# A change to a kernel

A Trainium2 kernel in raw Bass. Each change is traced through the code before it is run; then its result is given, and at the end why.

## The inputs

From the reference program:

~~~python
D_MODEL = 1024
BATCH = 1
SEQ = 256
DEPTH = 1
CHUNK = 64
N_MEM = 256
HEAD_DIM = 64
D_MIX = D_MODEL
FOX_HEADS = D_MIX // 2 // HEAD_DIM
CHK_HEADS = D_MIX // 2 // HEAD_DIM
D_FOX = FOX_HEADS * HEAD_DIM
D_CHK = CHK_HEADS * HEAD_DIM
LEFT_CHUNKS = 8
BAND = (LEFT_CHUNKS + 1) * CHUNK
MAX_REL = 128
N_REL = 2 * MAX_REL + 1
Q_BLOCK = 128
MEM_HEADS = 4
MEM_HEAD_DIM = D_MODEL // MEM_HEADS
D_FF = 4 * D_MODEL
EPS = 1e-6
D_IN = 3 * D_FOX + FOX_HEADS + 3 * D_CHK
GDN_HEAD_K = 128
GDN_HEAD_V = 128
GDN_HEADS = D_MODEL // GDN_HEAD_V
GDN_CONV = 4
GDN_CHUNK = 64
GDN_QK_DIM = GDN_HEADS * GDN_HEAD_K
GDN_V_DIM = GDN_HEADS * GDN_HEAD_V
GDN_CONV_DIM = 2 * GDN_QK_DIM + GDN_V_DIM
ATT_HEAD_DIM = 128
ATT_HEADS = D_MODEL // ATT_HEAD_DIM
ATT_KV_HEADS = 2
ATT_Q_DIM = ATT_HEADS * ATT_HEAD_DIM
ATT_KV_DIM = ATT_KV_HEADS * ATT_HEAD_DIM
IDX_HEADS = 8
IDX_DIM = 64
TOPK_MAX = 256
ROPE_THETA = 500000.0
ROPE_FRACTION = 4
D_FF_2 = 4 * D_MODEL
_drawn_inputs = setup_inputs
def setup_inputs(seed=0):
    out = dict(first_inputs(seed))
    for name, value in second_inputs(seed + 1).items():
        if name != "x":
            out[name + "_2"] = value
    return out
def setup_inputs(seed=0):
    import zlib
    import numpy as np
    out = dict(_drawn_inputs(seed))
    spreads = {}
    factors = {'norm_mix_g_2': 6.238,
     'gdn_norm_g_2': 8.0,
     'q_norm_g_2': 23.12,
     'k_norm_g_2': 22.991,
     'norm_mlp_g_2': 15.334}
    for name, (base, spread) in spreads.items():
        noise = np.random.default_rng([zlib.crc32(name.encode()), seed]).standard_normal(out[name].shape)
        drawn = base * np.exp(spread * noise) if base else spread * noise
        out[name] = __import__('jax').numpy.asarray(drawn.astype(out[name].dtype))
    for name, factor in factors.items():
        out[name] = (out[name] * factor).astype(out[name].dtype)
    return out
~~~

## The kernel

This version passes the check below. Parts that the changes do not touch are left out, as marked.

~~~python
from contextlib import ExitStack
import numpy as np
import concourse.bass as bass
from concourse import mybir
F32 = mybir.dt.float32
F32R = mybir.dt.float32r
ALU = mybir.AluOpType
ACT = mybir.ActivationFunctionType
AX_X = mybir.AxisListType.X
P = 128
S = 256
NT = S // P
# ... lines 13 to 34 left out
BLOCK, FIRST = 32, 5
# ... lines 36 to 81 left out
def weight_units(w):
    units, of = [], {}
# ... lines 84 to 97 left out
        of[tag] = of.get(tag, []) + ids
# ... lines 99 to 120 left out
    group("ga", "A", "w_in_2", O_GA, D)
    group("gb", "A", "w_in_2", O_GB, D)
    group("out2", "A", "w_out_2", 0, D)
# ... lines 124 to 126 left out
    bank, uses = 0, [0] * 4
# ... lines 128 to 142 left out
    def wait(self, eng, sem, k=1):
# ... lines 144 to 146 left out
def build_program(nc, w, consts, small, rel, out):
    units, of = weight_units(w)
    NU = len(units)
    ctx = ExitStack()
    with ctx:
# ... lines 152 to 266 left out
        blk_a = sb("blk_a", [P, BLOCK, BLOCK], at=e2)
        e2.close()
        blk_u = junk[:].rearrange("p (k j) -> p k j", j=BLOCK)
# ... lines 270 to 317 left out
        back_mm, back_copied, dt_mm, dt_add, dt_done, kdec_done, ap_mm, ap_done = [sem(n) for n in (
            "back_mm", "back_copied", "dt_mm", "dt_add", "dt_done", "kdec_done", "ap_mm", "ap_done")]
        blk_zero, blk_out, blk_in, blk_done, blk_back, a_done, pa_done, pa_mm = [sem(n) for n in (
            "blk_zero", "blk_out", "blk_in", "blk_done", "blk_back", "a_done", "p_part_done", "p_part_mm")]
        um_in = [sem("um_in0"), sem("um_in1")]
# ... lines 323 to 359 left out
        def unit_mm(pe, u, hi, lo, fresh=None, parts=range(4)):
# ... lines 361 to 367 left out
            if q["before"] is not None and parts[0] == 0:
# ... lines 369 to 372 left out
            if q["form"] == "A":
                for kk in parts:
# ... lines 375 to 384 left out
            else:
                for part in parts:
# ... lines 387 to 396 left out
            if parts[-1] == 3:
# ... lines 398 to 430 left out
        def tile_mm(pe, u, t, hi, lo, fresh=None, parts=range(4)):
# ... lines 432 to 434 left out
            for kk in parts:
# ... lines 436 to 740 left out
        PAIRS = [of[tag][j] for tag, j in (("out", -2), ("mq", 0), ("mo", -2), ("ff1", 0), ("ff2", -2), ("akv", 0), ("out2", -2),
# ... lines 742 to 901 left out
        def hidden_act(act, tag):
            for j in range(16 + 2):
                if j in (4, 6):
# ... lines 905 to 907 left out
                    else:
                        for g in range(2):
                            wait_added(act, "out2", g, t)
# ... lines 911 to 1014 left out
        def both(ap, n=NT):
# ... lines 1016 to 1061 left out
        def rope(dve, v, t, parts):
            n = parts[0][2][0].shape[-1]
            heads = parts[-1][1]
            tmp = [rope_t[:, j, 0:heads * n].rearrange("p (h d) -> p h d", h=heads) for j in range(4)]
            for j, o in enumerate((0, n, n, 0)):
                for a, b, tables in parts:
# ... lines 1068 to 1254 left out
        def gate_act(act, tag, j):
            u = of[tag][j]
            act.wait_ge(unit_done, u + 1)
            base = {"z": 0, "ga": 4, "gb": 8}[tag] + (j // 2) * 2
            for t in range(NT):
                n = base + t
                if tag == "gb" or j > 1 and tag == "ga":
                    wait_read(act, u - 2)
                cs = slice((j // 2) * 512, (j // 2 + 1) * 512)
                act.activation(zg[:, t, cs] if tag == "z" else tanh_g[:, n % 2, :], acc[units[u]["banks"][t]][:], ACT.Tanh, scale=0.5).then_inc(gate_tanh, 1)
        def gate_dve(dve, tag, j):
# ... lines 1266 to 1268 left out
            base = {"z": 0, "ga": 4, "gb": 8}[tag] + 2 * g
            for t in range(NT):
# ... lines 1271 to 1275 left out
                elif tag == "ga":
# ... lines 1277 to 1361 left out
            for hh in range(4):
                ts = slice(n * P, (n + 1) * P)
                i = pe.matmul(aux[b][:, hh * P:(hh + 1) * P], sel_l[0:40, 4 * g + hh, ts], sel_r[0:40, ts], start=True, stop=True)
            i.then_inc(dt_mm, 1)
        def dt_dve(dve, b):
            n, g = b // 2, b % 2
            dve.wait_ge(dt_mm, b + 1)
            dve.tensor_tensor(DT[:, n, 4 * g:4 * g + 4, :], aux[b][:].rearrange("p (h s) -> p h s", h=4),
                              both(cst[:, C_DMASK:C_DMASK + P], 4), ALU.add).then_inc(dt_add, 1)
        def dt_act(act, b):
            n, g = b // 2, b % 2
            act.wait_ge(dt_add, b + 1)
            v = DT[:, n, 4 * g:4 * g + 4, :]
            act.activation(v, v, ACT.Exp).then_inc(dt_done, 1)
        def kdec_dve(dve):
            dve.wait_ge(dt_done, 2)
            dve.tensor_tensor(kdec[:], khat[:, 0], DT[:, 0, :, P - 1:P].broadcast_to([P, GH, GD]), ALU.mult).then_inc(kdec_done, 1)
            dve.wait_ge(kdec_done, 1)
        def ap_pe(pe, k, b):
            n, g = b // 2, b % 2
            pe.wait_ge(back_copied, 8 + 4 * k)
            for hh in range(4):
                h = 4 * g + hh
                i = pe.matmul(aux[b][:, hh * P:(hh + 1) * P], khT[:, n, h, :], kbqT[:, n, k, h, :], start=True, stop=True)
            i.then_inc((ap_mm, pa_mm)[k], 1)
        def ap_dve(dve, k, b):
            n, g = b // 2, b % 2
            dve.wait_ge((ap_mm, pa_mm)[k], b + 1)
            dve.wait_ge(dt_done, b + 1)
            hs = slice(4 * g, 4 * g + 4)
            dve.tensor_tensor(APT[:, k, n, hs, :], four(aux[b]), DT[:, n, hs, :], ALU.mult).then_inc((a_done, pa_done)[k], 1)
        def level(l):
            return both(cst[:, C_LEVEL + l * P:C_LEVEL + (l + 1) * P], 4)
        FREE = (0, 1) if units[of["gb"][2]]["banks"][0] else (2, 3)
        T_BANK = (aux[2], acc[FREE[0]])
        U_BANK = (aux[3], acc[FREE[1]])
        R_BANK = tuple(acc[(b + 2) % 4] for b in FREE)
        NLEV = LEVELS - FIRST
        def bt_event(n, l, g):
            return 2 * (NLEV * n + l - FIRST) + g + 1
        t_event = bt_event
        def y_event(n, l, g):
            return 2 * ((NLEV + 1) * n + l - FIRST + 1) + g + 1
        def u_event(n, l, g):
            return 2 * (NLEV * n + l - FIRST - 1) + g + 1
        PITCH = BLOCK * (P + 1)
        blk_dram = [nc.dram_tensor(name, (NT, GH, P // BLOCK, PITCH), F32, kind="Internal").ap() for name in ("blk_a_dram", "blk_u_dram")]
        def rows_dram(d, n):
            return d[n].rearrange("h b q -> h (b q)")[:, 0:P * P].rearrange("h (r c) -> r h c", c=P)
        def diagonal_dram(d):
            return d.rearrange("n h b q -> (n h b) q")[:, 0:BLOCK * P].rearrange("p (i c) -> p i c", c=P)[:, :, 0:BLOCK]
        def blocks_zero_sp(sp):
            sp.wait_ge(cst_in, 16)
            flat = blk_dram[1].rearrange("n h b q -> (n h b q)").rearrange("(p k f) -> p k f", p=P, k=16)
            sp.dma_start(flat, cst[:, C_ZERO:C_ZERO + P + 1].unsqueeze(1).broadcast_to([P, 16, P + 1])).then_inc(blk_zero, 16)
        def blocks_in_sp(sp):
            for n in range(NT):
                sp.wait_ge(a_done, 2 * (n + 1))
                sp.dma_start(rows_dram(blk_dram[0], n), APT[:, 0, n]).then_inc(blk_out, 16)
            sp.wait_ge(blk_out, 16 * NT)
            sp.wait_ge(back_mm, 12)
            for half in range(2):
                sp.dma_start(blk_a[half * HALF:(half + 1) * HALF], diagonal_dram(blk_dram[0])).then_inc(blk_in, 16)
        def blocks_out_sp(sp):
            sp.wait_ge(blk_zero, 16)
            sp.wait_ge(blk_done, 1)
            for half in range(2):
# ... lines 1429 to 1455 stand in the diff
                        pool.wait_ge(y_mm, y_event(n, l - 1, g))
                    pool.tensor_tensor(Bt[:, g], APT[:, 0, n, 4 * g:4 * g + 4, :], level(l), ALU.mult).then_inc(bt_done, 1)
        def inv_first_pe(pe, n):
            for g in range(2):
                pe.wait_ge(um_in[n], 16)
                for hh in range(4):
                    i = pe.transpose(aux[g][:, hh * P:(hh + 1) * P], Um[n][:, g, hh, :], ident())
                i.then_inc(y_mm, 1)
        def inv_tr_pe(pe, n, l, g):
            pe.wait_ge(t_done, t_event(n, l - 1, g))
            for hh in range(4):
                i = pe.transpose(U_BANK[g][:, hh * P:(hh + 1) * P], Tm[:, g, hh, :], ident())
            i.then_inc(ut_mm, 1)
        def inv_pe(pe, n, between):
            for l in range(FIRST, LEVELS):
                for g in range(2):
                    pe.wait_ge(bt_done, bt_event(n, l, g))
                    if l == FIRST:
                        pe.wait_ge(y_copied, y_event(n, l - 1, g))
                    else:
                        pe.wait_ge(t_done, t_event(n, l - 1, g))
                    for hh in range(4):
                        i = pe.matmul(aux[g][:, hh * P:(hh + 1) * P], Bt[:, g, hh, :], Tm[:, g, hh, :], start=True, stop=True)
                    i.then_inc(y_mm, 1)
                    if l > FIRST:
                        inv_tr_pe(pe, n, l, g)
                between(2 * (l - FIRST))
                for g in range(2):
                    pe.wait_ge(y_copied, y_event(n, l, g))
                    if l > FIRST:
                        pe.wait_ge(u_copied, u_event(n, l, g))
                    if n == 0 and l == FIRST and g:
                        for b, count in released(of["gb"][1]):
                            pe.wait_ge(acc_free[b], count)
                    for hh in range(4):
                        i = pe.matmul(T_BANK[g][:, hh * P:(hh + 1) * P], Um[n][:, g, hh, :], Yb[:, g, hh, :], start=True, stop=True)
                    i.then_inc(ty_mm, 1)
                between(2 * (l - FIRST) + 1)
        def inv_act_u(act, n, l, g):
            act.wait_ge(ut_mm, u_event(n, l, g))
            act.activation(Um[n][:, g], four(U_BANK[g]), ACT.Copy).then_inc(u_copied, 1)
        def inv_act(act, n, after):
            for l in range(FIRST - 1, LEVELS):
                for g in range(2):
                    act.wait_ge(y_mm, y_event(n, l, g))
                    dst = Tm if l < FIRST else Yb
                    act.activation(dst[:, g], four(aux[g]), ACT.Copy).then_inc(y_copied, 1)
                    if l > FIRST:
                        inv_act_u(act, n, l, g)
                after(l)
        def inv_dve(dve, n, after):
            for l in range(FIRST, LEVELS):
                for g in range(2):
                    dve.wait_ge(ty_mm, t_event(n, l, g))
                    dve.tensor_tensor(Tm[:, g], Tm[:, g], four(T_BANK[g]), ALU.subtract).then_inc(t_done, 1)
                after(l)
        def heads(pe, bank, g, f):
            for hh in range(4):
                a, b = f(4 * g + hh, hh)
                i = pe.matmul(bank[:, hh * P:(hh + 1) * P], a, b, start=True, stop=True)
            return i
        def res_pe(pe, k):
            for g in range(2):
                if k == 0:
                    pe.wait_ge(u_copied, u_event(0, LEVELS, g))
                    heads(pe, R_BANK[g], g, lambda h, hh: (Um[0][:, g, hh, :], vb[:, 0, h, :])).then_inc(r_mm, 1)
                if k == 1:
                    pe.wait_ge(r_copied, g + 1)
                    heads(pe, R_BANK[g], g, lambda h, hh: (APT[:, 1, 0, h, :], vnew[:, h, :])).then_inc(r_mm, 1)
                if k == 2:
                    pe.wait_ge(kdec_done, 1)
                    pe.wait_ge(r_copied, 2 + g + 1)
                    heads(pe, R_BANK[g], g, lambda h, hh: (kdec[:, h, :], vnew[:, h, :])).then_inc(r_mm, 1)
                if k == 3:
# ... lines 1530 to 1574 left out
                act.wait_ge(r_copied, 2 + g + 1)
            else:
                act.wait_ge(o_done, g + 1)
            if 8 * n + 4 * g:
                act.wait_ge(o_ss, 8 * n + 4 * g)
            for hh in range(4):
                c = 52 + 8 * n + 4 * g + hh
                act.activation(junk[:, hh * P:(hh + 1) * P], vb[:, n, 4 * g + hh, :], ACT.Square,
                               accum_out=hsum[:, c:c + 1]).then_inc(o_ss, 1)
        def merge_pool(pool, n, g):
            c = 52 + 8 * n + 4 * g
            pool.wait_ge(o_ss, 8 * n + 4 * (g + 1))
            pool.tensor_scalar(hsum[:, c:c + 4], hsum[:, c:c + 4], 1.0 / GD, EPS, ALU.mult, ALU.add)
            pool.drain()
            pool.tensor_tensor(hrms[:, c:c + 4], hsum[:, c:c + 4], half[:, 0:4], ALU.pow).then_inc(o_rms, 1)
        def merge_dve(dve, n, g):
            dve.wait_ge(o_rms, 2 * n + g + 1)
            dve.drain()
            for hh in range(4):
                h = 4 * g + hh
                o, c = vb[:, n, h, :], 52 + 8 * n + h
                dve.scalar_tensor_tensor(o, o, hrms[:, c:c + 1], zg[:, n, h * GD:(h + 1) * GD], ALU.mult, ALU.mult)
            dve.drain()
            cs = slice(g * 512, (g + 1) * 512)
            dve.scalar_tensor_tensor(xn[:, n, cs], xn[:, n, cs], 0.5, vb[:, n, 4 * g:4 * g + 4, :].rearrange("p h d -> p (h d)"),
                                     ALU.mult, ALU.add).then_inc(merged_done, 1)
        def plain_add(dve, tag, g, tiles=range(NT)):
            for t in tiles:
                wait_piece(dve, tag, g, t)
                b, cs = units[half_unit(tag, g)]["banks"][t], slice(g * 512, (g + 1) * 512)
                if tag == "down":
                    dve.wait_ge(r2_done, NT + t + 1)
                    dve.scalar_tensor_tensor(x[:, t, cs], acc[b][:], r2_col("mlp2", t), x[:, t, cs], ALU.mult, ALU.add).then_inc(acc_free[b], 1)
                else:
                    dve.tensor_tensor(x[:, t, cs], x[:, t, cs], acc[b][:], ALU.add).then_inc(acc_free[b], 1)
        def wait_added(eng, tag, g, t):
            b, n = released(of[tag][(g + 1) * len(of[tag]) // 2 - 1])[t]
            eng.wait_ge(acc_free[b], n)
        GATES = [("z", j) for j in range(4)] + [("ga", j) for j in range(4)] + [("gb", j) for j in range(4)]
        def gate_pair(q):
            return GATES[q - 1] if q >= 6 and q % 2 == 0 else None
        TOPK_UNITS = [("qkv", 0), ("qkv", 1), ("z", 0), ("z", 1), ("qkv", 2), ("qkv", 3), ("z", 2), ("z", 3)]
        def dsa_parts(i):
            return [(4 + q // 4, q % 4) for q in range(3 * i, 3 * i + 3) if q < 6 * 4]
        block = ctx.enter_context(nc.Block())
        @block.sync
        def _(sp):
            xr = w["x"][0].rearrange("(t p) d -> p t d", p=P)
            for t in range(NT):
                sp.dma_start(x[:, t, :], xr[:, t, :]).then_inc(x_in, 16)
            sp.dma_start(cst[:, 0:P], consts[:, 0:P]).then_inc(id_in, 16)
            sp.dma_start(sm[:, 0:V_NARROW], small[:, 0:V_NARROW]).then_inc(gain_in, 16)
            gpos = {of["fk"][0]: ("g_mix_post", 0), of["mo"][0]: ("g_mem_post", 4), of["ff2"][0]: ("g_ff_post", 8)}
            for u in range(NU):
                if u == 2:
                    sp.dma_start(sm[:, V_NARROW:], small[:, V_NARROW:]).then_inc(small_in, 16)
                    sp.dma_start(cst[:, P:], consts[:, P:]).then_inc(cst_in, 16)
                if u == 3:
                    sp.dma_start(mem[:], w["mem"][0].rearrange("(t p) d -> p t d", p=P)).then_inc(mem_in, 16)
                if u == 5:
                    sp.dma_start(relb[:], rel).then_inc(rel_in, 16)
                if u in gpos:
                    name, n = gpos[u]
                    if n:
                        sp.wait_ge(x_done, n)
                    sp.dma_start(gpost[:], w[name].broadcast_to([P, D])).then_inc(gpost_in, 16)
                if u == of["ff2"][0]:
# ... lines 1642 to 1647 stand in the diff
                dst = w_raw[u % RAW_SLOTS][:].rearrange("p (c n) -> p c n", c=units[u]["src"].shape[1])
                sp.dma_start(dst, units[u]["src"]).then_inc(w_loaded[u % RAW_SLOTS], 16)
            for g in range(2):
                for t in range(NT):
                    wait_added(sp, "down", g, t)
                    cs = slice(g * 512, (g + 1) * 512)
                    sp.dma_start(out[t * P:(t + 1) * P, cs], x[:, t, cs]).then_inc(stored, 16)
            sp.wait_ge(stored, 16 * 2 * NT)
        @block.gpsimd
        def _(pool):
            pool.wait_ge(set_done, 1)
            for n in ("mix", "mem"):
                for t in range(NT):
                    rstd_pool(pool, n, t)
            pool.wait_ge(gate_ct, 1)
            pool.wait_ge(cst_in, 16)
            pool.tensor_tensor(sel_l[0:8], sel_r[0:8, :].unsqueeze(1).broadcast_to([8, 8, S]),
                               cst[0:8, C_SEL:C_SEL + 8].unsqueeze(2).broadcast_to([8, 8, S]), ALU.mult).then_inc(sel_done, 1)
            rstd_y_pool(pool, 0, (0, 1))
            rstd_y_pool(pool, 1, (0,))
            rstd_y_pool(pool, 1, (1,))
            for post, pre in (("p_out", "mpre"), ("p_mo", "ff"), ("p_ff2", "mix2")):
                for t in range(NT):
                    rstd_pool(pool, post, t)
                    if pre == "mix2":
                        rstd_pool(pool, pre, t)
                if pre != "mix2":
                    for t in range(NT):
                        {"mpre": rstd_pool, "ff": r2_pool}[pre](pool, pre, t)
            gates2_pool(pool)
            conv_pool(pool, 0)
            conv_pool(pool, 1)
            aqk_pool(pool)
            for j in range(2, 10):
                conv_pool(pool, j)
            tok_rms_pool(pool, 0)
            conv_pool(pool, 10)
            conv_pool(pool, 11)
            tok_rms_pool(pool, 1)
            for n in range(NT):
                inv_pool(pool, n)
            for g in range(2):
                merge_pool(pool, 0, g)
            merge_pool(pool, 1, 0)
            merge_pool(pool, 1, 1)
            for t in range(NT):
                r2_pool(pool, "mlp2", t)
        @block.scalar
        def _(act):
            def x_piece(g, t):
                if g == 0:
                    act.wait_ge(x_in, 16 * NT)
            nt_act_stats(act, "mix", x, x_piece)
            for q in range(4):
                unit_hi(act, 0, q)
            act.wait_ge(gain_in, 16)
            nt_act(act, "mix", h_hi)
            for u in range(1, AHEAD):
                unit_hi(act, u)
            act_group(act, "fq")
            act.wait_ge(small_in, 16)
            act.activation(ws_hi[:], ws_raw, ACT.Copy).then_inc(ws_hi_done, 1)
            act_group(act, "fk")
            narrow_act(act, 8)
            act_unit(act, "fv", 0)
            act_unit(act, "fv", 1)
            advance_hi(act, of["cq"][0])
# ... lines 1715 to 1770 left out
            turn_act(act, "ff2", "p_ff2", "mix2", h_hi)
            act_unit(act, "akv", 0)
            act_unit(act, "akv", 1)
            narrow_act(act, 88)
            act_unit(act, "iq", 0)
            act_unit(act, "iq", 1)
            ik_act(act)
            act_unit(act, "aq", 0)
            gates2_act(act)
            idx_tr_act(act)
            act_unit(act, "aq", 1)
            gates2_act_eg(act)
            def between(j):
                if j % 2:
                    advance_hi(act, of["aq"][2 + j // 8], j // 2 % 4)
            idx_scores(act, "act", between)
            evacuate(act, "aq", 3)
            for k, (tag, j) in enumerate(TOPK_UNITS):
                advance_hi(act, of[tag][j])
                if k < 2:
                    aqk_act_squares(act, k)
                if k in (2, 3, 6, 7):
                    qkv_act_tanh(act, k - 2 if k < 4 else k - 4)
                if k == 4:
                    aqk_act_scale(act)
                if tag == "qkv":
                    qkv_act_in(act, j)
                elif j % 2:
                    gate_act(act, tag, j)
                if k == 5:
                    aqk_act(act)
            def between(i):
                for j, q in dsa_parts(i):
                    advance_hi(act, of["qkv"][j], q)
                    if j > 4 and q == 0:
                        qkv_act_in(act, j - 1)
                    if j > 5 and q == 2:
                        qkv_act_tanh(act, j - 2)
            attention_act(act, DSA, I_DSA, between)
            qkv_act_in(act, 9)
            qkv_act_tanh(act, 8)
            def gate_tick(q):
                advance_hi(act, of[GATES[q][0]][GATES[q][1]])
                if gate_pair(q):
                    gate_act(act, *gate_pair(q))
            for b in range(3):
                tok_act(act, b)
            advance_hi(act, of["qkv"][10])
            qkv_act_tanh(act, 9)
            for b in range(3, 6):
                tok_act(act, b)
            advance_hi(act, of["qkv"][11])
            qkv_act_in(act, 10)
            for b in range(6, 8):
                tok_act(act, b)
            gate_tick(4)
            qkv_act_in(act, 11)
            qkv_act_tanh(act, 10)
            gate_tick(5)
            qkv_act_tanh(act, 11)
            gate_tick(6)
            for b in range(4):
                dt_act(act, b)
            act.wait_ge(qkv_done, 12)
            for b in range(8, 12):
                tok_act(act, b)
            for b in range(12):
# ... lines 1838 to 1847 stand in the diff
                if l < FIRST:
                    res_act(act, 0)
                if l == FIRST:
                    res_act(act, 1)
                    res_act(act, 2)
                if l == FIRST + 1:
                    for g in range(2):
                        merge_act(act, 0, g)
                if l == LEVELS - 1:
                    advance_hi(act, of["out2"][0])
            inv_act(act, 1, after)
            quad_act(act, aux[0], 0, 0)
            for g in range(2):
                inv_act_u(act, 1, LEVELS, g)
            quad_act(act, aux[1], 0, 1)
            vnew_act(act)
            for g in range(2):
                merge_act(act, 1, g)
            for g in range(2):
                quad_act(act, aux[g], 1, g)
            for q in range(4):
                advance_hi(act, of["out2"][1], q)
            advance_hi(act, of["out2"][2])
            for q in (0, 1):
                advance_hi(act, of["out2"][-1], q)
            for g in range(2):
                gain_act(act, "mlp2", 0, g)
            for q in (2, 3):
                advance_hi(act, of["out2"][-1], q)
            for g in range(2):
                gain_act(act, "mlp2", 1, g)
            hidden_act(act, "up")
            for u in of["down"]:
                advance_hi(act, u)
        @block.vector
        def _(dve):
            dve.memset(minus1[:], -1.0)
            dve.memset(half[:], -0.5).then_inc(set_done, 1)
            dve.memset(sel_a[:], 1.0)
            dve.memset(sel_r[:], 1.0)
            dve.wait_ge(id_in, 16)
            nt_dve_scale(dve, "mix", x, xn)
            for j in range(2):
                for q in (2 * j, 2 * j + 1):
                    unit_lo(dve, 0, q)
                nt_dve(dve, "mix", h_hi, h_lo, (2 * j, 2 * j + 1))
            for u in range(1, AHEAD):
                unit_lo(dve, u)
            for u in of["fq"]:
                advance_lo(dve, u)
            dve.wait_ge(ws_hi_done, 1)
            dve.tensor_tensor(ws_lo[:], ws_raw, ws_hi[:].bitcast(F32), ALU.subtract).then_inc(ws_lo_done, 1)
            for tag in ("fk", "fv"):
                for u in of[tag]:
                    advance_lo(dve, u)
            N.wait(dve, narrow_done)
            v8 = [gate8[:, j, :].rearrange("p (t h) -> p t h", t=NT) for j in range(5)]
            dve.tensor_tensor(v8[0], aux[1][:, 0:16].rearrange("p (t h) -> p t h", t=NT),
                              bc8[:, 0, :].unsqueeze(1).broadcast_to([P, NT, 8]), ALU.add)
            dve.drain()
            dve.scalar_tensor_tensor(v8[1], v8[0], -1.0, v8[0], ALU.mult, ALU.min).then_inc(gate_v, 1)
            advance_lo(dve, of["cq"][0])
            dve.wait_ge(gate_a, 2)
            dve.scalar_tensor_tensor(v8[4], v8[0], 0.0, v8[3], ALU.min, ALU.subtract).then_inc(gate_v, 1)
            dve.wait_ge(rel_in, 16)
            dve.memset(relb[0:CHUNK, :, 3 * CHUNK:4 * CHUNK], NEG).then_inc(rel_done, 1)
            advance_lo(dve, of["cq"][1])
# ... lines 1915 to 1961 left out
            advance_lo(dve, of["akv"][1])
            advance_lo(dve, of["iq"][0])
            gates2_dve_in(dve)
            advance_lo(dve, of["iq"][1])
            idx_rope_dve(dve)
            advance_lo(dve, of["aq"][0])
            gates2_dve(dve)
            advance_lo(dve, of["aq"][1])
            gates2_dve_sum(dve)
            def between(j):
                if j % 2 == 0 and j or j == NT * IH - 1:
                    q = (j - 1) // 2
                    advance_lo(dve, of["aq"][2 + q // 4], q % 4)
            idx_scores(dve, "dve", between)
            def tick(k):
                tag, j = TOPK_UNITS[k]
                advance_lo(dve, of[tag][j])
                if k in (1, 2, 5, 6):
                    conv_dve(dve, TOPK_UNITS[k - 1][1])
                if k in (3, 4, 7):
                    qkv_dve(dve, TOPK_UNITS[k - 3][1])
                if k == 4:
                    gate_dve(dve, "z", 1)
                if k == 3:
                    aqk_dve(dve)
            topk_dve(dve, tick)
            def between(i):
                if i == 0:
                    gate_dve(dve, "z", 3)
                    qkv_dve(dve, 3)
                for j, q in dsa_parts(i - 1) if i else []:
                    advance_lo(dve, of["qkv"][j], q)
                    if j > 4 and q == 1:
                        conv_dve(dve, j - 1)
                    if j > 5 and q == 3:
                        qkv_dve(dve, j - 2)
            attention_dve(dve, DSA, I_DSA, between)
            conv_dve(dve, 9)
            qkv_dve(dve, 8)
            def gate_tick(q):
                advance_lo(dve, of[GATES[q][0]][GATES[q][1]])
                if gate_pair(q):
                    gate_dve(dve, *gate_pair(q))
            for b in range(3):
                tok_dve(dve, b)
            advance_lo(dve, of["qkv"][10])
            qkv_dve(dve, 9)
            for b in range(3, 6):
                tok_dve(dve, b)
            advance_lo(dve, of["qkv"][11])
            conv_dve(dve, 10)
            for b in range(6, 8):
                tok_dve(dve, b)
            gate_tick(4)
            conv_dve(dve, 11)
            qkv_dve(dve, 10)
            gate_tick(5)
            qkv_dve(dve, 11)
            for k in range(4):
                tok_scale_dve(dve, k)
            for b in range(4):
                dt_dve(dve, b)
            gate_tick(6)
            for k in range(4, 8):
                tok_scale_dve(dve, k)
            kdec_dve(dve)
            gate_tick(7)
# ... lines 2029 to 2039 stand in the diff
            def after(l):
                if l == FIRST:
                    rhs_dve(dve)
                if l == FIRST + 1:
                    qs_dve(dve)
                    merge_dve(dve, 0, 0)
                if l == LEVELS - 1:
                    merge_dve(dve, 0, 1)
                    advance_lo(dve, of["out2"][0])
            inv_dve(dve, 1, after)
            for g in range(2):
                quad_dve(dve, aux[g], 0, g)
            o_dve(dve)
            for g in range(2):
                merge_dve(dve, 1, g)
            for g in range(2):
                quad_dve(dve, aux[g], 1, g)
            for q in range(4):
                advance_lo(dve, of["out2"][1], q)
            plain_add(dve, "out2", 0)
            advance_lo(dve, of["out2"][2])
            plain_add(dve, "out2", 1, [0])
            for q in (0, 1):
                advance_lo(dve, of["out2"][-1], q)
            for g in range(2):
                gain_dve(dve, "mlp2", 0, g)
            plain_add(dve, "out2", 1, [1])
            for q in (2, 3):
                advance_lo(dve, of["out2"][-1], q)
            for g in range(2):
                gain_dve(dve, "mlp2", 1, g)
            hidden_dve(dve, "up")
            for u in of["down"][:-1]:
                advance_lo(dve, u)
            plain_add(dve, "down", 0)
            advance_lo(dve, of["down"][-1])
            plain_add(dve, "down", 1)
        @block.tensor
        def _(pe):
            normed = [0]
            def nt(n, src):
                nt_pe(pe, n, src)
                normed[0] += KC
            def mm(tag, *js, hi=h_hi, lo=h_lo, fresh=False, parts=range(4)):
                for j in js or range(len(of[tag])):
                    first = fresh and j < (2 if units[of[tag][j]]["form"] == "A" else 1)
                    unit_mm(pe, of[tag][j], hi, lo, normed[0] - KC if first else None, parts)
            def hidden_mm(tag):
                for j in range(len(of[tag]) - 2):
                    if j < len(of[tag]) // 2:
                        pe.wait_ge(hid_lo_done, HB["ff1" if tag == "ff2" else "up"] + 2 * j + 2)
                    mm(tag, j, hi=hid_hi, lo=hid_lo)
                pair_mm(pe, of[tag][-2], hid_hi, hid_lo)
            def head_mm(tag):
                pair_mm(pe, of[tag][0], h_hi, h_lo, normed[0], lambda t: nt_tile_pe(pe, xn, t))
                normed[0] += NT * KC
            def x_tile(tag, t):
                for g in range(2):
                    if tag in TURN:
                        pe.wait_ge(x_done, 2 * NT * TURN[tag] + 2 * t + g + 1)
                    else:
                        wait_added(pe, tag, g, t)
                    quad_pe(pe, tile_bank(t, g), x, t, g)
            def hidden_head(tag):
                pair_mm(pe, of[tag][0], h_hi, h_lo, normed[0],
                        within=lambda t: x_tile({"ff1": "mo", "up": "out2"}[tag], 1) if t == 0 else None)
                normed[0] += NT * KC
                mm(tag, 2)
                hid_tr_pe(pe, tag)
                mm(tag, *range(3, len(of[tag])))
# ... lines 2110 to 2112 left out
            mm("fq", fresh=True)
            mm("fk")
            pe.wait_ge(ws_lo_done, 1)
            narrow_mm(pe, 0, 8)
            mm("fv", 0)
            narrow_tr(pe, 8)
            mm("fv", 1)
            mm("cq")
            mm("ck", 0)
# ... lines 2122 to 2125 left out
            mm("ck", 1)
# ... lines 2127 to 2129 left out
            mm("cv", 0)
            pe.wait_ge(nt_lo, normed[0])
            pe.wait_ge(sel_done, 1)
            fb_pe(pe, lambda j: mm("cv", 1, parts=[j]))
            def between(p):
                if p == 2:
                    wait_copied(pe, "cv")
                for tag, j, q in fox_parts(p):
                    mm(tag, j, hi=m_hi, lo=m_lo, parts=[q])
# ... lines 2139 to 2154 left out
            pair_mm(pe, of["out"][-2], h_hi, h_lo, within=lambda t: x_tile("out", 0) if t else None)
            pair_mm(pe, of["mq"][0], h_hi, h_lo, normed[0], within=lambda t: x_tile("out", 1) if t == 0 else None)
            normed[0] += NT * KC
            mm("mq", 2)
            mq_pe_tr(pe)
            mm("mq", 3)
            pe.wait_ge(mq_copied, NT)
            u0, u1 = of["mo"][:2]
            fresh = normed[0]
            normed[0] += NT * KC
            def between(p):
                if p == 0:
                    wait_copied(pe, "mq")
                if p == len(MEM) // 2 - 1:
                    pe.wait_ge(y_done, I_MEM + 2)
                    pe.wait_ge(l_done, I_MEM + len(MEM))
                    quad_pe(pe, Y_BANK[0][0], y, 0, 0)
                if p == len(MEM) // 2:
                    pe.wait_ge(y_done, I_MEM + 4)
                    quad_pe(pe, Y_BANK[0][1], y, 0, 1)
                    banks_free(pe, u0)
                    tile_mm(pe, u0, 0, h_hi, h_lo, fresh)
            attention_pe(pe, MEM, I_MEM, between)
            pe.wait_ge(y_done, I_MEM + 6)
            quad_pe(pe, Y_BANK[1][0], y, 1, 0)
            tile_mm(pe, u1, 0, h_hi, h_lo, fresh)
            pe.wait_ge(y_done, I_MEM + 8)
            quad_pe(pe, Y_BANK[1][1], y, 1, 1)
            tile_mm(pe, u0, 1, h_hi, h_lo, fresh).then_inc(unit_done, 1)
            tile_mm(pe, u1, 1, h_hi, h_lo, fresh).then_inc(unit_done, 1)
            pair_mm(pe, of["mo"][-2], h_hi, h_lo, within=lambda t: x_tile("mo", 0) if t else None)
            hidden_head("ff1")
            hidden_mm("ff2")
            head_mm("akv")
            narrow_mm(pe, 8, 88)
            mm("iq", 0)
            narrow_tr(pe, 88)
            mm("iq", 1)
            mm("aq", 0)
            gates2_pe(pe)
            idx_tr_pe(pe)
            mm("aq", 1)
            gates2_pe_tm(pe)
            def between(j):
                if j % 2:
                    mm("aq", 2 + j // 8, parts=[j // 2 % 4])
            idx_scores(pe, "pe", between)
            for k, (tag, j) in enumerate(TOPK_UNITS):
                mm(tag, j)
                if k == 5:
                    aqk_pe(pe)
            pe.wait_ge(aT_copied, 5)
            wait_copied(pe, "akv")
            def between(i):
                for j, q in dsa_parts(i):
                    mm("qkv", j, parts=[q])
            attention_pe(pe, DSA, I_DSA, between)
            pe.wait_ge(y_done, I_DSA + len(DSA))
            for b in range(8):
                tok_pe(pe, b)
                if b in (2, 5):
                    mm("qkv", 10 + b // 3)
            mm("ga", 0, 1)
            for b in range(4):
                dt_pe(pe, b)
                mm("ga", 2, parts=[b])
            for b in range(8, 12):
# ... lines 2222 to 2240 stand in the diff
                inv_tr_pe(pe, 0, LEVELS, g)
            inv_first_pe(pe, 1)
            wait_copied(pe, "gb")
            res_pe(pe, 0)
            inv_pe(pe, 1, lambda slot: res_pe(pe, slot + 1) if slot < 4 else None)
            pe.wait_ge(merged_done, 1)
            quad_pe(pe, aux[0], xn, 0, 0)
            for g in range(2):
                inv_tr_pe(pe, 1, LEVELS, g)
            pe.wait_ge(merged_done, 2)
            quad_pe(pe, aux[1], xn, 0, 1)
            u0, u1, u2, u3 = of["out2"]
            fresh = normed[0]
            normed[0] += NT * KC
            res_pe(pe, 5)
            banks_free(pe, u0)
            tile_mm(pe, u0, 0, h_hi, h_lo, fresh, (0, 1))
            res_pe(pe, 6)
            tile_mm(pe, u0, 0, h_hi, h_lo, fresh, (2, 3))
            tile_mm(pe, u1, 0, h_hi, h_lo, fresh)
            banks_free(pe, u2)
            tile_mm(pe, u2, 0, h_hi, h_lo, fresh, (0, 1, 2))
            pe.wait_ge(merged_done, NT + 1)
            quad_pe(pe, aux[0], xn, 1, 0)
            tile_mm(pe, u2, 0, h_hi, h_lo, fresh, (3,))
            tile_mm(pe, u0, 1, h_hi, h_lo, fresh, (0, 1))
            pe.wait_ge(merged_done, NT + 2)
            quad_pe(pe, aux[1], xn, 1, 1)
            tile_mm(pe, u0, 1, h_hi, h_lo, fresh, (2, 3)).then_inc(unit_done, 1)
            tile_mm(pe, u1, 1, h_hi, h_lo, fresh).then_inc(unit_done, 1)
            tile_mm(pe, u3, 0, h_hi, h_lo, fresh).then_inc(tile_done, 1)
            tile_mm(pe, u2, 1, h_hi, h_lo, fresh).then_inc(unit_done, 1)
            tile_mm(pe, u3, 1, h_hi, h_lo, fresh, (0, 1))
            x_tile("out2", 0)
            tile_mm(pe, u3, 1, h_hi, h_lo, fresh, (2, 3)).then_inc(unit_done, 1)
            hidden_head("up")
            hidden_mm("down")
_STREAMED = ["x", "mem", "w_in", "w_mk", "w_mv", "w_out", "w_mq", "w_mo", "w_ff1", "w_ff2", "g_mix_post", "g_mem_post",
             "g_ff_post", "w_in_2", "w_out_2", "w_mlp_up_2", "w_mlp_down_2"]
def kernel(**inputs):
    import concourse.bacc as _bacc
    from concourse.bass_utils import run_bass_kernel_spmd as _run
    a = {name: np.asarray(v) for name, v in inputs.items()}
    nc = _bacc.Bacc("TRN2", target_bir_lowering=False, num_devices=1)
    arrays = {f"in_{name}": np.ascontiguousarray(a[name]) for name in _STREAMED}
    arrays["in_constants"] = constants()
    arrays["in_small"] = small_inputs(a)
    arrays["in_rel_rows"] = rel_rows(a["rel_bias"])
    aps = {name: nc.dram_tensor(name, v.shape, mybir.dt.from_np(v.dtype), kind="ExternalInput").ap()
           for name, v in arrays.items()}
    out = nc.dram_tensor("out_dram", (S, D), F32, kind="ExternalOutput").ap()
    build_program(nc, {name: aps[f"in_{name}"] for name in _STREAMED}, aps["in_constants"], aps["in_small"],
                  aps["in_rel_rows"], out)
    r = _run(nc, [arrays], core_ids=[0])
    return r.results[0]["out_dram"].reshape(1, S, D)
~~~

## The check

Each version is built for the chip and then run in the instruction-level simulator with its race detector on. The run must end, and the outputs must be finite and agree with the reference within bounds. A version can fail by a data race, a semaphore race, a deadlock, NaN or inf, wrong values, a read of memory that it has not written, or a refusal by the build. The simulator fills memory that was never written with NaN and refuses most reads of bytes that still belong to an earlier tile.

## Change 1, to the kernel above

~~~diff
--- before.py
+++ after.py
@@ -1429,27 +1429,29 @@
                 sp.dma_start(diagonal_dram(blk_dram[1])[:, half::2, :], blk_u[half * HALF:(half + 1) * HALF]).then_inc(blk_back, 16)
             sp.wait_ge(blk_back, 32)
             for n in range(NT):
+                sp.wait_ge((pa_mm, pa_done)[n], 4)
                 sp.dma_start(Um[n][:].rearrange("p g h s -> p (g h) s"), rows_dram(blk_dram[1], n)).then_inc(um_in[n], 16)
         def blocks_unit_dve(dve):
             dve.memset(junk[:], 0.0)
             dve.drain()
             for half in range(2):
                 dve.memset(junk[half * HALF:(half + 1) * HALF, half:BLOCK * BLOCK // 2:BLOCK + 2], 1.0)
-        def blocks_dve(dve):
+        def blocks_dve(dve, steps):
             dve.wait_ge(blk_in, 32)
-            for i in range(BLOCK - 1):
+            for i in steps:
                 m, n, r = i + 1, BLOCK - 1 - i, i // 2 + 1
                 t = blk_t[:, 0:r * n].rearrange("p (c j) -> p c j", j=n)
                 dve.drain()
                 dve.tensor_tensor(t, blk_u[:, 0:r, i:i + 1].broadcast_to([P, r, n]), blk_a[:, i:i + 1, m:].broadcast_to([P, r, n]), ALU.mult)
                 dve.drain()
                 e = dve.tensor_tensor(blk_u[:, 0:r, m:], blk_u[:, 0:r, m:], t, ALU.subtract)
-            e.then_inc(blk_done, 1)
+            if i == BLOCK - 2:
+                e.then_inc(blk_done, 1)
         def inv_pool(pool, n):
             for l in range(FIRST, LEVELS):
                 for g in range(2):
                     if l == FIRST:
-                        pool.wait_ge(pa_done, 4)
+                        pool.wait_ge(pa_mm, 4)
                         if n:
                             pool.wait_ge(y_mm, y_event(0, LEVELS - 1, g))
                     else:
@@ -1642,6 +1644,7 @@
                     blocks_zero_sp(sp)
                 if u == of["out2"][0]:
                     blocks_in_sp(sp)
+                if u == of["out2"][1]:
                     blocks_out_sp(sp)
                 if u >= RAW_SLOTS:
                     sp.wait_ge(unit_done, u - RAW_SLOTS + 1)
@@ -1838,10 +1841,11 @@
                 back_act(act, b)
                 if b == 3:
                     gate_tick(7)
-            for q in range(8, 12):
+                if b == 7:
+                    gate_tick(8)
+            for q in range(9, 12):
                 gate_tick(q)
-            gate_act(act, *GATES[11])
-            inv_act(act, 0, lambda l: None)
+            inv_act(act, 0, lambda l: gate_act(act, *GATES[11]) if l < FIRST else None)
             for g in range(2):
                 inv_act_u(act, 0, LEVELS, g)
             def after(l):
@@ -2029,11 +2033,13 @@
             blocks_unit_dve(dve)
             for b in range(4):
                 ap_dve(dve, 0, b)
+            gate_tick(8)
+            blocks_dve(dve, range(0, 14))
+            gate_tick(9)
+            blocks_dve(dve, range(14, BLOCK - 1))
             for b in range(4):
                 ap_dve(dve, 1, b)
-            gate_tick(8)
-            blocks_dve(dve)
-            for q in range(9, 12):
+            for q in range(10, 12):
                 gate_tick(q)
             gate_dve(dve, *GATES[11])
             inv_dve(dve, 0, lambda l: gate_norm_dve(dve, l - FIRST) if l < FIRST + NT else None)
@@ -2222,19 +2228,17 @@
                 tok_pe(pe, b)
             for b in range(4):
                 back_pe(pe, b)
-            mm("ga", 3, parts=[0])
+            mm("ga", 3)
             for b in range(4, 8):
                 back_pe(pe, b)
-            mm("ga", 3, parts=[1])
             for b in range(4):
                 ap_pe(pe, 0, b)
-            mm("ga", 3, parts=[2])
-            mm("ga", 3, parts=[3])
             for b in range(8, 12):
                 back_pe(pe, b)
+            mm("gb", 0)
             for b in range(4):
                 ap_pe(pe, 1, b)
-            mm("gb")
+            mm("gb", 1, 2, 3)
             inv_first_pe(pe, 0)
             inv_pe(pe, 0, lambda slot: None)
             for g in range(2):
~~~

### Trace

1. Hunks in order.
 - `blocks_out_sp`: `Um[0]` load waits `pa_mm` 4, `Um[1]` load waits `pa_done` 4.
 - `blocks_dve`: takes `steps`; `blk_done` rises only after `i == 30`.
 - `inv_pool`: the first `Bt` write waits `pa_mm` 4 instead of `pa_done` 4.
 - SP: `blocks_out_sp` moves from unit `out2[0]` to `out2[1]`.
 - ACT: `gate_tick(8)` after `back_act(7)`; `gate_act(gb,3)` goes into `inv_act(0)` after its first pair of copies.
 - DVE: order becomes `ap_dve(0,*)`, tick 8, steps 0..13, tick 9, steps 14..30, `ap_dve(1,*)`, ticks 10 and 11.
 - PE: `ga[3]` whole, `gb[0]` before `ap_pe(1,*)`, then `gb[1..3]`, then `inv_first_pe(0)`.

2. The split of `blocks_dve`. For i=0: m=1, n=31, r=1; i=13: m=14, n=18, r=7; i=14: m=15, n=17, r=8; i=30: m=31, n=1, r=16. The ranges 0..13 and 14..30 cover 31 steps once. Each step starts with `dve.drain()`, so step 14 also follows whatever tick 9 issued. The first call ends with i=13 and increments nothing; the second ends with i=30 and gives `blk_done` 1. The second `wait_ge(blk_in, 32)` is already met. This closes.

3. Does the SP move hang? `blocks_in_sp` waits `a_done` 4 and `back_mm` 12. DVE issues `ap_dve(0,*)` before tick 8, and PE issues `back_pe(8..11)` before `gb[0]`. The raw load of `out2[0]` no longer sits behind `blk_done`. The load of `out2[1]` does, and needs DVE to finish step 30. That is safe if tick 9 does not itself need the raw data of `out2[1]`. Units 1..AHEAD-1 are prepared first, then `advance_lo(fq[0])`, which points to unit u+AHEAD. Before the change tick 8 ran ahead of `blk_done` while `out2[0]` loaded after it, so gb[0]+AHEAD was below `out2[0]`=gb[0]+4, giving AHEAD at most 3. Tick 9 then reaches at most `out2[0]`. No cycle shows.

4. ACT and `gate_act(gb,3)`. `inv_act(0)` first waits `y_mm` 1 and 2, from `inv_first_pe(0)`. That waits `um_in[0]`, hence `blk_done` and `pa_mm`, neither of which needs this gate. DVE's `gate_dve(gb,3)` waits for the gate, but it follows step 30 and `ap_dve(1,*)`. The gate waits `wait_read(u-2)`, which concerns gb[1], handled in DVE tick 10. `wait_copied(pe, "gb")` stands only after `inv_pe(0)`, and the first `t_done` comes after DVE passes the gate. No deadlock.

5. Does Pool still have the data of `APT[:,0]`? It formerly took `pa_done` 4, after all `ap_dve` calls. Now `pa_mm` 4 follows PE's wait on `back_copied` 12. `back_pe(8..11)` must reuse banks read by `ap_dve(0,*)`; its body is left out, so its wait on `a_done` cannot be quoted. SP offers no substitute for Pool. The printed lines do not decide this one, and no fault is claimed.

6. `Um[0]` and `Um[1]` may share bytes with other tensors; the allocations are left out. The waits separate the PE readers (`pa_mm`) from the DVE readers (`pa_done`). Nothing printed contradicts them.

7. Next, the PSUM banks of the moved read. `ap_pe(1,b)` writes `aux[b]` and increments `pa_mm`. `ap_dve(1,b)` reads `four(aux[b])`, then increments `pa_done`. For b=0 and 1 these are `aux[0]` and `aux[1]`. `inv_first_pe(0)` transposes into `aux[g]` for g=0 and 1, over all 512 columns. Its only printed wait is `um_in[0]` 16.

8. What orders that transpose after the DVE read? Before the change DVE ran `ap_dve(1,*)` ahead of `blocks_dve`, so `blk_done` 1 covered the reads, and the chain `blk_done`, `blk_back` 32, `um_in[0]` 16 carried it to PE. After the change `blk_done` is raised at step 30, and the reads stand behind it on DVE. The added wait for n=0 is `pa_mm` 4, a PE increment meaning only that the products were written. `pa_done` 4 is awaited after the `Um[0]` DMA has been issued, so it covers `um_in[1]` alone.

9. Could `mm("gb", 1, 2, 3)` carry the order instead? Banks first: pairs of units share halves, and `FREE` shows gb[2] on the opposite two accumulators to gb[1]. gb[2] and gb[3] need the banks of ga[2], ga[3], freed by `gate_dve(ga,3)` inside tick 8, before the reads. gb[1]'s own banks are those of gb[0]. Tick 10, which frees gb[1]'s banks, is awaited only in `inv_pe`, at n=0, l=FIRST, g=1.

10. Weights next. By step 3, tick q prepares unit q+AHEAD. AHEAD is at least 2 if the initial `range(1, AHEAD)` loops are to do anything. Then gb[3]'s low part is prepared in tick 9 or earlier, also ahead of `ap_dve(1,*)`. The bodies of `advance_lo` and `unit_mm` are left out, so this is an inference. With it, PE can finish gb[3] with no signal that DVE issued after step 30.

11. Other paths to PE: SP's stream waits `unit_done`, a PE count. Pool's `bt_done` now comes from `pa_mm`, and is awaited only after `inv_first_pe(0)`. ACT's hi preparation at ticks up to 9 needs no late DVE result. None contains `pa_done`.

12. Consequence: PE's write of `aux[0]` and DVE's read of `aux[0]` in `ap_dve(1,0)` are unordered, likewise for `aux[1]`. The Trainium skill's PSUM page says two engines on one bank and quadrant at once raise a collision and that such banks must be guarded by semaphores. DMA latency usually leaves DVE time to finish its four products, but a latency is not an ordering.

13. Weighing. Block steps, unit stream and gate order close. The strongest fault is the missing cover for the `aux[0]`/`aux[1]` reads once `ap_dve(1,*)` moved behind `blk_done`; it needs no value to go wrong for a race detector to report it. The unseen `advance_lo` is the remaining doubt. The forecast is a data race on a PSUM bank.

Verdict before the run: it fails with a data race (chance of passing: 27 in 100).

### Result

The version failed with a data race.

~~~text
PsumBankConflict: PSUM bank conflict (core 0): PE WRITE(aux0) and the earlier DVE READ(aux0) both use PSUM bank 4, partitions 0-31, and nothing orders them: the earlier instruction is DVE instruction #771 and engine PE is only synchronized with DVE instructions through #770.
Prior Instruction I-3750 : DVE TensorTensor wait:S[dt_done]>=1 out=[dt.float32@s_APT_set+2048:[[4096, 128], [1, 512]]] in=[dt.float32@aux0_set:[[512, 128], [1, 512]], dt.float32@s_DT_set:[[2048, 128], [1, 512]]] op=AluOpType.mult  update:S[p_part_done]++1
Current Instruction I-8741 :  PE Matmult wait:S[um_in0]>=16 out=[dt.float32@aux0_set:[[512, 128], [1, 128]]] in=[dt.float32@s_cst_set:[[1768, 128], [1, 128]], dt.float32@s_Um0_set:[[1024, 128], [1, 128]]] start_tensor_calc=True stop_tensor_calc=True is_transpose=True tile_size=(128, 128) tile_position=(0, 0) 
~~~

## Trying a fix

Steps 7 to 12 found it: I-3750 is `ap_dve(1, 0)` (#771), I-8741 the transpose in `inv_first_pe(pe, 0)`; #770 is likely step 30. The first `T_BANK[0]` write has the same gap on `aux[2]`. PE needs `pa_done` 4, once, before both.

~~~diff
--- before.py
+++ after.py
@@ -2240,4 +2240,5 @@
                 ap_pe(pe, 1, b)
             mm("gb", 1, 2, 3)
+            pe.wait_ge(pa_done, 4)
             inv_first_pe(pe, 0)
             inv_pe(pe, 0, lambda slot: None)
~~~

Four `pa_done` increments put all reads of `aux[0]` to `aux[3]` before the transposes and the first `T_BANK[0]` write; the copies into `Tm` and `Yb` inherit the order. DVE reaches `ap_dve(1, 3)` without needing `inv_first_pe(0)`, so no cycle appears. Remaining risk: Pool's `pa_mm` wait and the early `Um[0]` load rest on left-out allocations and on `back_pe`; a hidden race there would show now. Chance of passing: 85 in 100.

The patched version passed the check.

The run confirms that `pe.wait_ge(pa_done, 4)` closes the reported race; the patched version was not run on a chip. For the banks it adds more order than needed: 2 covers `aux[0]` and `aux[1]`, and `aux[3]` is first rewritten after a `t_done`, which DVE raises later than these reads. "The same gap on `aux[2]`" is false by step 4: `y_copied` 3 follows `gate_act(gb,3)`, whose wait needs tick 10. The body of `wait_read` is left out, so this rests on step 4's reading of it. The wait for 4 also keeps the transposes from starting before `ap_dve(1,2)` and `ap_dve(1,3)` have finished. A wait in `inv_first_pe` for `pa_done` `g + 1` would order `aux[0]` and `aux[1]`; whether the copies into `Tm` and `Yb` need more rests on left-out allocations.

## Why change 1 failed

The rule is that two engines on one bank and quadrant need an ordering; it comes from the message and the Trainium skill's PSUM page. Before the change the reads stood ahead of the instruction that raised `blk_done`, so PE's wait on the load covered them. On a chip the hazard is real: the page measures collisions with wrong data. Whether the DMA delay hides it there is not run.

The trace in hindsight. Steps 7 and 8 decided it and hold. Step 9's "awaited only in `inv_pe`" is too narrow: by step 4 ACT's `gate_act(gb,3)` also waits for tick 10, though that comes after the first transposes and cannot cover them. Steps 3, 9 and 10 rested on the left-out `advance_lo` and `unit_mm`; the message shows that no such path covers the read. Steps 5 and 6 left doubts over Pool's `pa_mm` wait and the bytes of `Um`; the patched version keeps both waits unchanged, so in the simulator neither fails. That settles nothing about the chip.

To carry over. When accesses to a PSUM bank are moved behind the instruction whose semaphore another engine relied on, recheck what orders that engine's next access, read or write, to the same bank and quadrant; a count raised by the producing matmul does not show that the reader has finished.
